# A change to a kernel

A Trainium2 kernel in Tile. Each change is traced through the code before it is run; then its result is given, and at the end why.

## The inputs

From the reference program:

~~~python
D_MODEL = 1024
BATCH = 1
SEQ = 256
DEPTH = 2
N_A_LAYERS = DEPTH // 2
N_B_LAYERS = DEPTH - N_A_LAYERS
DN_HEADS = 8
DN_HEAD_K = 128
DN_HEAD_V = 128
DN_CONV = 4
DN_CHUNK = 64
DN_KEY_WIDTH = DN_HEADS * DN_HEAD_K
DN_VAL_WIDTH = DN_HEADS * DN_HEAD_V
DN_QKV_WIDTH = 2 * DN_KEY_WIDTH + DN_VAL_WIDTH
DN_IN_WIDTH = DN_QKV_WIDTH + DN_VAL_WIDTH + 2 * DN_HEADS
NSA_HEADS = 16
NSA_KV_GROUPS = 4
NSA_HEAD_DIM = 64
NSA_REP = NSA_HEADS // NSA_KV_GROUPS
NSA_WIDTH = NSA_HEADS * NSA_HEAD_DIM
N_BRANCH = 3
CMP_BLOCK = 32
CMP_STRIDE = 16
CMP_HIDDEN = 128
SEL_BLOCK = 64
SEL_TOPK = 16
WINDOW = 512
Q_BLOCK = 128
FORCED_SCORE = 1.0e4
NSA_IN_WIDTH = NSA_WIDTH + N_BRANCH * NSA_WIDTH + N_BRANCH * NSA_HEADS
SHARED_KV_WIDTH = N_BRANCH * 2 * NSA_KV_GROUPS * NSA_HEAD_DIM
ROPE_THETA = 10000.0
NORM_EPS = 1e-6
DEEPNORM_ALPHA = (2.0 * DEPTH) ** 0.25
DEEPNORM_BETA = (8.0 * DEPTH) ** -0.25
kernel_name = 'yoco_gdn_nsa_deepnorm_hybrid'
~~~

The reference program's inputs, by name, type and shape:

~~~text
x: float32 [1, 256, 1024]
a_w_in: float32 [1, 1024, 4112]
a_conv_w: float32 [1, 4, 3072]
a_a_log: float32 [1, 8]
a_dt_bias: float32 [1, 8]
a_norm_w: float32 [1, 128]
a_w_out: float32 [1, 1024, 1024]
a_ln_w: float32 [1, 1024]
a_ln_b: float32 [1, 1024]
s_w_kv: float32 [1024, 1536]
s_pe_k: float32 [32, 64]
s_pe_v: float32 [32, 64]
s_w1_k: float32 [32, 64, 128]
s_w2_k: float32 [128, 64]
s_w1_v: float32 [32, 64, 128]
s_w2_v: float32 [128, 64]
b_w_in: float32 [1, 1024, 4144]
b_w_out: float32 [1, 1024, 1024]
b_ln_w: float32 [1, 1024]
b_ln_b: float32 [1, 1024]
~~~

## The kernel

This version passes the check below.

~~~python
import math
from contextlib import ExitStack
import numpy as np
import concourse.bass as bass
import concourse.tile as tile
from concourse import mybir
from concourse._compat import with_exitstack
F32 = mybir.dt.float32
F32R = mybir.dt.float32r
BF16 = mybir.dt.bfloat16
AF = mybir.ActivationFunctionType
ALU = mybir.AluOpType
AX = mybir.AxisListType
PSUM = bass.MemoryType.PSUM
P = 128
T = 256
D = 1024
NH = 8
SQRT2 = float((2.0 * 2) ** 0.25)
EPS = 1e-6
UNIT = 129 * 128
NRAW, NSPL, AHEAD, NPOOL, NWARM = 3, 8, 3, 320, 10
NEG = -1e30
C_ID, C_TRI, C_SUF, C_M16, C_BLK, NCON_A = 0, 128, 256, 384, 512, 520
C_CM0, C_CM1, C_ROW, C_BD, C_ROPE, C_KC, NCON_B = 0, 272, 544, 548, 552, 1064, 1192
def make_consts():
    c = np.zeros((P, NCON_A), np.float32)
    p = np.arange(P)[:, None]
    f = np.arange(P)[None, :]
    c[:, C_ID:C_ID + P] = p == f
    c[:, C_TRI:C_TRI + P] = p <= f
    c[:, C_SUF:C_SUF + P] = p > f
    c[:, C_M16:C_M16 + P] = (p // 32 == f // 32) & (p % 32 < 16) & (f % 32 >= 16)
    c[:, C_BLK:C_BLK + 8] = p // 16 == np.arange(8)[None, :]
    ca = c
    c = np.zeros((P, NCON_B), np.float32)
    cm = np.where(f <= p, np.float32(0), np.float32(NEG))
    n = np.arange(16)[None, :]
    for off, t in ((C_CM0, p), (C_CM1, p + P)):
        c[:, off:off + P] = cm
        c[:, off + P:off + 2 * P] = cm
        c[:, off + 256:off + 272] = np.where((n < 15) & (16 * n + 31 <= t), np.float32(0), np.float32(NEG))
    c[:, C_ROW:C_ROW + 1] = p >= 31
    c[:32, C_BD:C_BD + 2] = p[:32] // 16 == np.arange(2)[None, :]
    half = 32
    inv = (10000.0 ** (-np.arange(half, dtype=np.float64) / half)).astype(np.float32)
    def tab(pos):
        ang = pos.astype(np.float32)[:, None] * inv[None, :]
        co, si = np.cos(ang).astype(np.float32), np.sin(ang).astype(np.float32)
        return np.concatenate([co, co], 1), np.concatenate([-si, si], 1)
    for t in range(2):
        co, si = tab(np.arange(P) + t * P)
        s = np.float32(64 ** -0.5)
        for i, a in enumerate((co * s, si * s, co, si)):
            o = C_ROPE + (t * 4 + i) * 64
            c[:, o:o + 64] = a
    co, si = tab(np.minimum(np.arange(16) * 16 + 31, 255))
    for i, a in enumerate((co, si)):
        a = np.concatenate([a.T, a.T], 0)
        c[:, C_KC + i * 64:C_KC + (i + 1) * 64] = np.tile(a, (1, 4))
    return ca, c
@with_exitstack
def trunk(ctx: ExitStack, tc: tile.TileContext, I: dict, out: bass.AP, dbg=None):
    nc = tc.nc
    V, S, G, PE = nc.vector, nc.scalar, nc.gpsimd, nc.tensor
    cp = ctx.enter_context(tc.tile_pool(name="cp", bufs=1))
    ring = ctx.enter_context(tc.tile_pool(name="ring", bufs=4))
    xp_ = ctx.enter_context(tc.tile_pool(name="xp", bufs=1))
    sm = ctx.enter_context(tc.tile_pool(name="sm", bufs=2))
    dr = ctx.enter_context(tc.tile_pool(name="dr", bufs=1, space=bass.MemoryType.DRAM))
    pj = ctx.enter_context(tc.tile_pool(name="pj", bufs=2, space=PSUM))
    ph = ExitStack()
    pg = ph.enter_context(tc.tile_pool(name="pg", bufs=6, space=PSUM))
    b8 = ph.enter_context(tc.tile_pool(name="b8", bufs=8))
    b4 = ph.enter_context(tc.tile_pool(name="b4", bufs=3))
    wk = ph.enter_context(tc.tile_pool(name="wk", bufs=3))
    def big(name, shape, dt=F32):
        return b8.tile(shape, dt, tag="b8", name=name)
    def xtile(tag, name, dt=F32R, shape=(P, 8, T)):
        return xp_.tile(list(shape), dt, tag=tag, name=name)
    def bank(name):
        return pg.tile([P, 512], F32, tag="pg", name=name)
    def pjb(name):
        return pj.tile([P, 512], F32, tag="pj", name=name)
    def dump(name, ap):
        if dbg is not None and name in dbg:
            nc.sync.dma_start(dbg[name], ap)
    order = ([("wqkv", i) for i in range(24)] + [("wz", i) for i in range(8)] +
             [("wo", i) for i in range(8)] + [("skv", i) for i in range(4, 12)] +
             [("skv", i) for i in range(0, 4)] + [("bq", i) for i in range(4)] +
             [("w1", i) for i in range(4)] + [("bq", i) for i in range(4, 8)] +
             [("bz", i) for i in range(24)] + [("bo", i) for i in range(8)])
    index = {k: i for i, k in enumerate(order)}
    raws, splits = {}, {}
    state = {"l": 0, "s": 0}
    def load_to(n):
        while state["l"] < min(n, len(order)):
            k = order[state["l"]]
            t = ring.tile([P, 1024], F32, tag="raw", name=f"raw_{k[0]}_{k[1]}", bufs=NRAW)
            nc.sync.dma_start(t, I[k[0]][k[1]])
            raws[k] = t
            state["l"] += 1
    def split_to(n):
        while state["s"] < min(n, len(order)):
            load_to(state["s"] + NRAW)
            k = order[state["s"]]
            state["s"] += 1
            if k[0] == "w1":
                continue
            r = raws[k]
            h = ring.tile([P, 1024], F32R, tag="whi", name=f"hi_{k[0]}_{k[1]}", bufs=NSPL)
            l = ring.tile([P, 1024], F32R, tag="wlo", name=f"lo_{k[0]}_{k[1]}", bufs=NSPL)
            S.copy(h, r)
            for e, c in ((G, slice(0, NPOOL)), (V, slice(NPOOL, 1024))):
                e.tensor_tensor(l[:, c], r[:, c], h[:, c].bitcast(F32), op=ALU.subtract)
            splits[k] = (h, l)
    def get(k):
        split_to(index[k] + AHEAD)
        return raws[k] if k[0] == "w1" else splits[k]
    def fm_part(ps, k, half, ah, al_):
        wh, wl = get(k)
        wh = wh.rearrange("p (k f) -> p k f", k=8)
        wl = wl.rearrange("p (k f) -> p k f", k=8)
        for kt in range(4 * half, 4 * half + 4):
            PE.matmul(ps[:, 0:T], wh[:, kt, :], ah[:, kt, :], start=kt == 0, stop=False)
            PE.matmul(ps[:, 0:T], wh[:, kt, :], al_[:, kt, :], start=False, stop=False)
            PE.matmul(ps[:, 0:T], wl[:, kt, :], ah[:, kt, :], start=False, stop=kt == 7)
    def proj_fm(k, ah, al_, name):
        ps = pjb(name)
        for half in range(2):
            fm_part(ps, k, half, ah, al_)
        return ps
    def tm_part(ps, k, part, t, ah, al_):
        wh, wl = get(k)
        wh = wh.rearrange("p (k f) -> p k f", k=2)
        wl = wl.rearrange("p (k f) -> p k f", k=2)
        tt = slice(t * P, (t + 1) * P)
        for k4 in range(2):
            kt = part * 2 + k4
            PE.matmul(ps, ah[:, kt, tt], wh[:, k4, :], start=kt == 0, stop=False)
            PE.matmul(ps, al_[:, kt, tt], wh[:, k4, :], start=False, stop=False)
            PE.matmul(ps, ah[:, kt, tt], wl[:, k4, :], start=False, stop=kt == 7)
    fills = []
    def fill(n):
        for _ in range(n):
            if fills:
                fills.pop(0)()
    def add_tm(w, c, ts_, ah, al_, done):
        pst = {}
        def unit(part, t):
            if part == 0:
                pst[t] = pjb(f"p{w}{c}{t}")
            tm_part(pst[t], (w, 4 * c + part), part, t, ah, al_)
            if part == 3:
                done(c, t, pst[t])
        for part in range(4):
            for t in ts_:
                fills.append(lambda part=part, t=t: unit(part, t))
    xT = big("xT", [P, 8, T])
    wba = cp.tile([P, 8, 16], F32, name="wba")
    nc.scalar.dma_start(wba, I["wba"])
    for q in range(4):
        nc.sync.dma_start(xT[:, 2 * q:2 * q + 2, :], I["xT"][:, 2 * q:2 * q + 2, :])
    load_to(1)
    al = cp.tile([P, 2, NH], F32, name="al")
    nc.scalar.dma_start(al, I["al"].partition_broadcast(P))
    con = cp.tile([P, NCON_A], F32, name="con")
    nc.gpsimd.dma_start(con, I["ca"])
    cw = cp.tile([P, 24, 4], F32, name="cw")
    nc.gpsimd.dma_start(cw, I["cw"])
    load_to(2)
    nw = cp.tile([P, 1], F32, name="nw")
    nc.gpsimd.dma_start(nw, I["nw"])
    ident = con[:, C_ID:C_ID + P]
    tri = con[:, C_TRI:C_TRI + P]
    ones = cp.tile([P, 1], F32, name="ones")
    V.memset(ones, 1.0)
    mhalf = cp.tile([P, 16], F32, name="mhalf")
    G.memset(mhalf, -0.5)
    phalf = cp.tile([P, 16], F32, name="phalf")
    G.memset(phalf, 0.5)
    xh = xtile("xh", "xh")
    xl = xtile("xl", "xl")
    for q in range(4):
        c = slice(2 * q, 2 * q + 2)
        S.copy(xh[:, c, :], xT[:, c, :])
        V.tensor_tensor(xl[:, c, :], xT[:, c, :], xh[:, c, :].bitcast(F32), op=ALU.subtract)
    gps = bank("gps")
    warm = wk.tile([P, 512], BF16, tag="w1", name="warm", bufs=6)
    V.memset(warm, 0.0)
    wps = pjb("warm")
    for _ in range(NWARM):
        PE.matmul(wps, warm[:, 0:P], warm, start=True, stop=True)
    for kt in range(8):
        PE.matmul(gps[0:16, T:2 * T], wba[:, kt, :], xT[:, kt, :], start=kt == 0, stop=kt == 7)
    split_to(2)
    ba = wk.tile([16, T], F32, tag="w1", name="ba", bufs=6)
    V.tensor_copy(ba, gps[0:16, T:2 * T])
    for t in range(2):
        PE.transpose(gps[:, t * 16:(t + 1) * 16], ba[:, t * P:(t + 1) * P], ident[0:16, 0:16])
    lg = gps[:, 0:32].rearrange("p (t a h) -> p t a h", t=2, a=2)
    ea = cp.tile([P, NH], F32, name="ea")
    S.activation(ea, al[:, 0, :], AF.Exp)
    beta = cp.tile([P, 2, NH], F32, name="beta")
    S.activation(beta, lg[:, :, 0, :], AF.Exp, scale=-1.0)
    V.tensor_scalar_add(beta, beta, 1.0)
    V.reciprocal(beta, beta)
    s_ = cp.tile([P, 2, NH], F32, name="s_")
    V.tensor_tensor(s_, lg[:, :, 1, :], al[:, 1:2, :].to_broadcast([P, 2, NH]), op=ALU.add)
    na = cp.tile([P, 2, NH], F32, name="na")
    V.tensor_scalar(na, s_, -1.0, None, op0=ALU.mult)
    V.tensor_tensor(na, na, s_, op=ALU.min)
    e_ = cp.tile([P, 2, NH], F32, name="e_")
    S.activation(e_, na, AF.Exp)
    y_ = cp.tile([P, 2, NH], F32, name="y_")
    V.tensor_scalar_add(y_, e_, 2.0)
    V.reciprocal(y_, y_)
    V.tensor_tensor(y_, y_, e_, op=ALU.mult)
    y2 = cp.tile([P, 2, NH], F32, name="y2")
    V.tensor_tensor(y2, y_, y_, op=ALU.mult)
    po = cp.tile([P, 2, NH], F32, name="po")
    V.tensor_scalar(po, y2, 1.0 / 17.0, None, op0=ALU.mult)
    for k in (15, 13, 11, 9, 7, 5, 3):
        V.scalar_tensor_tensor(po, po, 1.0 / k, y2, op0=ALU.add, op1=ALU.mult)
    V.scalar_tensor_tensor(po, po, 1.0, y_, op0=ALU.add, op1=ALU.mult)
    V.tensor_scalar(s_, s_, 0.0, None, op0=ALU.max)
    V.scalar_tensor_tensor(po, po, 2.0, s_, op0=ALU.mult, op1=ALU.add)
    g = cp.tile([P, 2, NH], F32, name="g")
    for t in range(2):
        V.scalar_tensor_tensor(g[:, t, :], po[:, t, :], -1.0, ea, op0=ALU.mult, op1=ALU.mult)
    dump("g", g)
    dump("beta", beta)
    cps = bank("cps")
    gc = cp.tile([P, 24], F32, name="gc")
    def decay():
        PE.matmul(cps[:, 0:16], tri, g.rearrange("p t h -> p (t h)"), start=True, stop=True)
        PE.matmul(cps[:, 16:24], con[:, C_SUF:C_SUF + P], g[:, 0, :], start=True, stop=True)
        V.tensor_copy(gc, cps[:, 0:24])
        for q in range(2):
            hs = slice(4 * q, 4 * q + 4)
            rows = [bank(f"gr{q}{t}") for t in range(2)]
            for t in range(2):
                for h in range(4):
                    PE.matmul(rows[t][:, h * P:(h + 1) * P], g[:, t, 4 * q + h:4 * q + h + 1].to_broadcast([P, P]),
                              tri, start=True, stop=True)
            for h in range(4):
                hh = 4 * q + h
                r0, r1 = rows[0][:, h * P:(h + 1) * P], rows[1][:, h * P:(h + 1) * P]
                V.tensor_scalar(E1[:, hh, 0:P], r0, gc[:, hh:hh + 1], 0.0, op0=ALU.subtract, op1=ALU.min)
                V.tensor_scalar(E1[:, hh, P:T], r1, gc[:, 16 + hh:17 + hh], 0.0, op0=ALU.add, op1=ALU.min)
                V.tensor_scalar(E2[:, hh, :], r1, gc[:, 8 + hh:9 + hh], 0.0, op0=ALU.subtract, op1=ALU.min)
            S.activation(E1[:, hs, :], E1[:, hs, :], AF.Exp)
            S.activation(E2[:, hs, :], E2[:, hs, :], AF.Exp)
            trib = tri[:, None, :].to_broadcast([P, 4, P])
            G.tensor_tensor(E1[:, hs, 0:P], E1[:, hs, 0:P], trib, op=ALU.mult)
            G.tensor_tensor(E2[:, hs, :], E2[:, hs, :], trib, op=ALU.mult)
    E1 = big("E1", [P, NH, T])
    E2 = b4.tile([P, NH, P], F32, tag="b4", name="E2")
    def conv_silu(ps, hd, dst):
        y = wk.tile([P, T], F32, tag="w1", name=f"cv{hd}", bufs=6)
        S.activation(y, ps[:, 0:T], AF.Copy, scale=cw[:, hd, 3:4])
        for i in (2, 1, 0):
            s = 3 - i
            V.scalar_tensor_tensor(y[:, s:], ps[:, 0:T - s], cw[:, hd, i:i + 1], y[:, s:],
                                   op0=ALU.mult, op1=ALU.add)
        S.activation(dst, y, AF.Silu)
    kf = big("kf", [P, NH, T])
    MT1 = big("MT1", [P, NH, T])
    MT2 = b4.tile([P, NH, P], F32, tag="b4", name="MT2")
    AT1, AT2 = E1, E2
    ssk = cp.tile([P, NH, 2], F32, name="ssk")
    sb = cp.tile([P, NH, 2], F32, name="sb")
    nk = cp.tile([P, NH, 2], F32, name="nk")
    scrM = dr.tile([2 * NH * UNIT], F32, name="scrM")
    scrX = dr.tile([2, P, 256], F32, name="scrX")
    def diag_ap(t):
        return bass.AP(tensor=t.tensor, offset=t.offset, ap=[[16 * 128 + 16, 128], [128, 16], [1, 16]])
    def post_k(h):
        kk = bank(f"kk{h}")
        PE.matmul(kk[:, 0:T], kf[:, h, 0:P], kf[:, h, :], start=True, stop=True)
        PE.matmul(kk[:, T:T + P], kf[:, h, P:T], kf[:, h, P:T], start=True, stop=True)
        for t in range(2):
            dg = wk.tile([P, P], F32, tag="w1", name=f"dg{h}{t}", bufs=6)
            V.tensor_tensor_reduce(out=dg, in0=kk[:, t * T:t * T + P], in1=ident, scale=1.0, scalar=0.0,
                                   op0=ALU.mult, op1=ALU.add, accum_out=ssk[:, h, t:t + 1])
        V.tensor_scalar_add(ssk[:, h, :], ssk[:, h, :], EPS)
        G.tensor_tensor(nk[:, h, :], ssk[:, h, :], phalf[:, 0:2], op=ALU.pow)
        V.reciprocal(sb[:, h, :], ssk[:, h, :])
        V.tensor_tensor(sb[:, h, :], sb[:, h, :], beta[:, :, h], op=ALU.mult)
        V.scalar_tensor_tensor(MT1[:, h, :], kk[:, 0:T], sb[:, h, 0:1], E1[:, h, :], op0=ALU.mult, op1=ALU.mult)
        V.scalar_tensor_tensor(MT2[:, h, :], kk[:, T:T + P], sb[:, h, 1:2], E2[:, h, :],
                               op0=ALU.mult, op1=ALU.mult)
        if h % 4 == 3:
            for t in range(2):
                src = MT1[:, h - 3:h + 1, 0:P] if t == 0 else MT2[:, h - 3:h + 1, :]
                d = bass.AP(tensor=scrM.tensor, offset=scrM.offset + (t * NH + h - 3) * UNIT,
                            ap=[[128, 128], [UNIT, 4], [1, 128]])
                nc.gpsimd.dma_start(d, src)
    Vt = big("Vt", [P, 2, NH, P])
    vfs = {}
    def post_v(h):
        vt = bank(f"vt{h}")
        for t in range(2):
            PE.transpose(vt[:, t * P:(t + 1) * P], vfs[h][:, t * P:(t + 1) * P], ident)
        for t in range(2):
            S.activation(Vt[:, t, h, :], vt[:, t * P:(t + 1) * P], AF.Copy, scale=nk[:, h, t:t + 1])
    for h in range(NH):
        ps = proj_fm(("wqkv", 2 * h), xh, xl, f"pv{h}")
        if h == 0:
            decay()
        else:
            post_k(h - 1)
        vfs[h] = wk.tile([P, T], F32, tag="w1", name=f"vf{h}", bufs=6)
        conv_silu(ps, 2 * NH + h, vfs[h])
        ps = proj_fm(("wqkv", 2 * h + 1), xh, xl, f"pk{h}")
        if h:
            post_v(h - 1)
        conv_silu(ps, h, kf[:, h, :])
    ya = wk.tile([P, 2, 16, 16], F32, tag="Y", name="ya", bufs=4)
    yb = wk.tile([P, 2, 16, 16], F32, tag="Y", name="yb", bufs=4)
    Bd, Xs, XsT, fs_ = ya[:, 0], ya[:, 1], yb[:, 0], yb[:, 1]
    G.memset(Xs, 0.0)
    for r in range(16):
        G.memset(Xs[:, r, r:r + 1], 1.0)
    Xc = wk.tile([P, 2, 16, 16], F32, tag="Y", name="Xc", bufs=4)
    X = [None, None]
    blk = con[:, C_BLK:C_BLK + 8]
    m16 = con[:, C_M16:C_M16 + P][:, None, :].to_broadcast([P, NH, P])
    Ms, Ys = [None, None], {}
    lo, hi = slice(0, 64), slice(64, 128)
    def inv_substitute():
        nc.gpsimd.dma_start(Bd, diag_ap(scrM))
        for r in range(15):
            n = 15 - r
            tm = fs_
            V.tensor_tensor(tm[:, 0:n, 0:r + 1], Bd[:, r, r + 1:16].unsqueeze(2).to_broadcast([P, n, r + 1]),
                            Xs[:, r:r + 1, 0:r + 1].to_broadcast([P, n, r + 1]), op=ALU.mult)
            V.tensor_tensor(Xs[:, r + 1:16, 0:r + 1], Xs[:, r + 1:16, 0:r + 1], tm[:, 0:n, 0:r + 1],
                            op=ALU.subtract)
        V.tensor_copy(XsT, Xs.rearrange("p a b -> p b a"))
        nc.gpsimd.dma_start(scrX[0], Xs.rearrange("p a b -> p (a b)"))
        nc.gpsimd.dma_start(scrX[1], XsT.rearrange("p a b -> p (a b)"))
        for m in range(2):
            nc.gpsimd.dma_start(Xc[:, m], bass.AP(tensor=scrX.tensor, offset=scrX.offset + m * P * 256,
                                                  ap=[[16, 128], [2048, 16], [1, 16]]))
    def inv_expand(t):
        X[t] = big(f"X{t}", [P, 2, NH, P])
        for m in range(2):
            xo = X[t][:, m].rearrange("p u (b i) -> p u b i", b=8)
            V.tensor_tensor(xo, Xc[:, m, t * 8:(t + 1) * 8, None, :].to_broadcast([P, 8, 8, 16]),
                            blk[:, None, :, None].to_broadcast([P, 8, 8, 16]), op=ALU.mult)
        Ms[t] = b4.tile([P, NH, P], F32, tag="b4", name=f"Ms{t}")
        G.tensor_tensor(Ms[t], MT1[:, :, 0:P] if t == 0 else MT2, m16, op=ALU.mult)
    def inv_y16(t, q):
        yp = bank(f"yp{t}{q}")
        for h in range(4):
            PE.matmul(yp[:, h * P:(h + 1) * P], Ms[t][:, 4 * q + h, :], X[t][:, 0, 4 * q + h, :],
                      start=True, stop=True)
        Ys[t, q] = wk.tile([P, 4, P], F32, tag="Y", name=f"Y{t}{q}", bufs=4)
        S.copy(Ys[t, q].rearrange("p a b -> p (a b)"), yp)
    def inv_x16(t, q):
        Y = Ys[t, q]
        x1p = bank(f"x1p{t}{q}")
        x2p = bank(f"x2p{t}{q}")
        for h in range(4):
            PE.matmul(x1p[:, h * P:(h + 1) * P], X[t][:, 1, 4 * q + h, :], Y[:, h, :], start=True, stop=True)
            PE.matmul(x2p[:, h * P:(h + 1) * P], Y[:, h, :], X[t][:, 1, 4 * q + h, :], start=True, stop=True)
        for m, pp in ((0, x1p), (1, x2p)):
            xx = X[t][:, m, 4 * q:4 * q + 4, :].rearrange("p a b -> p (a b)")
            V.tensor_tensor(xx, xx, pp, op=ALU.subtract)
    def inv_y32(t):
        yp = bank(f"y32{t}")
        for h in range(NH):
            for b in range(2):
                l_, h_ = slice(64 * b, 64 * b + 32), slice(64 * b + 32, 64 * b + 64)
                M_ = MT1[l_, h, h_] if t == 0 else MT2[l_, h, h_]
                PE.matmul(yp[h_, h * 32:(h + 1) * 32], M_, X[t][l_, 0, h, l_], start=True, stop=True)
        Ys[t, 2] = wk.tile([P, NH, 32], F32, tag="Y", name=f"Y32{t}", bufs=4)
        for b in range(2):
            h_ = slice(64 * b + 32, 64 * b + 64)
            S.copy(Ys[t, 2][h_].rearrange("p a b -> p (a b)"), yp[h_, 0:256])
    def inv_x32(t):
        Y = Ys[t, 2]
        xp = bank(f"x32{t}")
        for h in range(NH):
            for b in range(2):
                l_, h_ = slice(64 * b, 64 * b + 32), slice(64 * b + 32, 64 * b + 64)
                PE.matmul(xp[h_, h * 32:(h + 1) * 32], X[t][h_, 1, h, h_], Y[h_, h, :], start=True, stop=True)
                PE.matmul(xp[l_, h * 32:(h + 1) * 32], Y[h_, h, :], X[t][h_, 1, h, h_], start=True, stop=True)
        for b in range(2):
            l_, h_ = slice(64 * b, 64 * b + 32), slice(64 * b + 32, 64 * b + 64)
            S.mul(X[t][h_, 0, :, l_], xp[h_, 0:256].rearrange("p (a b) -> p a b", a=8), -1.0)
            V.tensor_scalar(X[t][l_, 1, :, h_], xp[l_, 0:256].rearrange("p (a b) -> p a b", a=8), -1.0, None,
                            op0=ALU.mult)
    def inv_y64(t):
        yp = bank(f"y64{t}")
        for h in range(NH):
            M_ = MT1[lo, h, hi] if t == 0 else MT2[lo, h, hi]
            PE.matmul(yp[hi, h * 64:(h + 1) * 64], M_, X[t][lo, 0, h, lo], start=True, stop=True)
        Ys[t, 3] = wk.tile([P, NH, 64], F32, tag="Y", name=f"Y64{t}", bufs=4)
        S.copy(Ys[t, 3][hi].rearrange("p a b -> p (a b)"), yp[hi, :])
    def inv_x64(t):
        xp = bank(f"x64{t}")
        for h in range(NH):
            PE.matmul(xp[lo, h * 64:(h + 1) * 64], Ys[t, 3][hi, h, :], X[t][hi, 1, h, hi], start=True, stop=True)
        V.tensor_scalar(X[t][lo, 1, :, hi], xp[lo, :].rearrange("p (a b) -> p a b", a=8), -1.0, None, op0=ALU.mult)
    sqp = cps
    qfs = {}
    def post_q(h):
        qf = qfs[h]
        sq = wk.tile([P, T], F32, tag="w1", name=f"sq{h}", bufs=6)
        S.activation(sq, qf, AF.Square)
        qk = bank(f"qk{h}")
        PE.matmul(qk[:, 0:T], kf[:, h, 0:P], qf, start=True, stop=True)
        PE.matmul(qk[:, T:T + P], kf[:, h, P:T], qf[:, P:T], start=True, stop=True)
        for t in range(2):
            PE.matmul(sqp[:, 32 + t * 8 + h:33 + t * 8 + h], sq[:, t * P:(t + 1) * P], ones, start=True, stop=True)
        V.scalar_tensor_tensor(AT1[:, h, :], qk[:, 0:T], sb[:, h, 0:1], E1[:, h, :], op0=ALU.mult, op1=ALU.mult)
        V.scalar_tensor_tensor(AT2[:, h, :], qk[:, T:T + P], sb[:, h, 1:2], E2[:, h, :],
                               op0=ALU.mult, op1=ALU.mult)
    steps = {2: [lambda: inv_expand(0)], 3: [lambda: inv_expand(1), lambda: inv_y16(0, 0)],
             4: [lambda: inv_y16(0, 1), lambda: inv_x16(0, 0), lambda: inv_y16(1, 0)],
             5: [lambda: inv_x16(0, 1), lambda: inv_y16(1, 1), lambda: inv_x16(1, 0)],
             6: [lambda: inv_y32(0), lambda: inv_x16(1, 1), lambda: inv_x32(0)],
             7: [lambda: inv_y32(1), lambda: inv_y64(0), lambda: inv_x32(1)]}
    for h in range(NH):
        ps = proj_fm(("wqkv", 16 + h), xh, xl, f"pq{h}")
        if h == 0:
            post_k(NH - 1)
            inv_substitute()
        else:
            post_q(h - 1)
        if h == 1:
            post_v(NH - 1)
        qfs[h] = wk.tile([P, T], F32, tag="w1", name=f"qf{h}", bufs=6)
        conv_silu(ps, NH + h, qfs[h])
        for f in steps.get(h, ()):
            f()
    dump("MT1", MT1)
    zs = big("zs", [P, 2, D])
    def z_done(c, t, ps):
        S.activation(zs[:, t, c * 512:(c + 1) * 512], ps, AF.Silu)
    for c in range(2):
        add_tm("wz", c, (0, 1), xh, xl, z_done)
    lnp = {}
    def load_ln(nm, t):
        lnp[nm] = t
        nc.gpsimd.dma_start(t, I[nm].partition_broadcast(P))
    Z1 = Vt
    ops = {}
    def s_z1(q):
        zp = bank(f"z1p{q}")
        for h in range(4):
            PE.matmul(zp[:, h * P:(h + 1) * P], X[0][:, 1, 4 * q + h, :], Vt[:, 0, 4 * q + h, :],
                      start=True, stop=True)
        S.copy(Z1[:, 0, 4 * q:4 * q + 4, :].rearrange("p a b -> p (a b)"), zp)
    def s_lp(q):
        lp = bank(f"lp{q}")
        for h in range(4):
            PE.matmul(lp[:, h * P:(h + 1) * P], MT1[:, 4 * q + h, P:T], Z1[:, 0, 4 * q + h, :], start=True, stop=True)
        v2 = Vt[:, 1, 4 * q:4 * q + 4, :].rearrange("p a b -> p (a b)")
        V.tensor_tensor(v2, v2, lp, op=ALU.subtract)
    def s_z2(q):
        zp = bank(f"z2p{q}")
        for h in range(4):
            PE.matmul(zp[:, h * P:(h + 1) * P], X[1][:, 1, 4 * q + h, :], Vt[:, 1, 4 * q + h, :],
                      start=True, stop=True)
        S.copy(Z1[:, 1, 4 * q:4 * q + 4, :].rearrange("p a b -> p (a b)"), zp)
    def s_o1(q):
        op = ops[0, q] = bank(f"o1{q}")
        for h in range(4):
            PE.matmul(op[:, h * P:(h + 1) * P], AT1[:, 4 * q + h, 0:P], Z1[:, 0, 4 * q + h, :], start=True, stop=True)
    def s_o2(q):
        op = ops[1, q] = bank(f"o2{q}")
        for h in range(4):
            c = slice(h * P, (h + 1) * P)
            PE.matmul(op[:, c], AT1[:, 4 * q + h, P:T], Z1[:, 0, 4 * q + h, :], start=True, stop=False)
            PE.matmul(op[:, c], AT2[:, 4 * q + h, :], Z1[:, 1, 4 * q + h, :], start=False, stop=True)
    rr, ogs = {}, {}
    epsq = cp.tile([P, 2, NH], F32, name="epsq")
    def rms(t, q):
        sq = wk.tile([P, 4, P], F32, tag="Y", name=f"osq{t}{q}", bufs=4)
        S.activation(sq.rearrange("p a b -> p (a b)"), ops[t, q], AF.Square)
        ms = sm.tile([P, 4], F32, tag="ms", name=f"ms{t}{q}")
        V.tensor_reduce(ms, sq, axis=AX.X, op=ALU.add)
        V.scalar_tensor_tensor(ms, ms, 1.0 / 128, epsq[:, t, 4 * q:4 * q + 4], op0=ALU.mult, op1=ALU.add)
        rr[t, q] = sm.tile([P, 4], F32, tag="r", name=f"r{t}{q}", bufs=4)
        G.tensor_tensor(rr[t, q], ms, mhalf[:, 0:4], op=ALU.pow)
    def gate(t, q):
        og = ogs[t, q] = wk.tile([P, 4, P], F32, tag="Y", name=f"og{t}{q}", bufs=4)
        for h in range(4):
            c = (4 * q + h) * P
            V.scalar_tensor_tensor(og[:, h, :], ops[t, q][:, h * P:(h + 1) * P], rr[t, q][:, h:h + 1],
                                   zs[:, t, c:c + P], op0=ALU.mult, op1=ALU.mult)
    def out_t(t, q):
        tp = bank(f"otp{t}{q}")
        for h in range(4):
            PE.transpose(tp[:, h * P:(h + 1) * P], ogs[t, q][:, h, :], ident)
        oh = oTh[:, 4 * q:4 * q + 4, t * P:(t + 1) * P]
        tp3 = tp.rearrange("p (a b) -> p a b", a=4)
        S.activation(oh, tp3, AF.Copy, scale=nw)
        V.scalar_tensor_tensor(oTl[:, 4 * q:4 * q + 4, t * P:(t + 1) * P], tp3, nw, oh.bitcast(F32),
                               op0=ALU.mult, op1=ALU.subtract)
    fill(1)
    post_q(NH - 1)
    V.tensor_scalar(epsq, sqp[:, 32:48].rearrange("p (t h) -> p t h", t=2), EPS, EPS * 128,
                    op0=ALU.add, op1=ALU.mult)
    inv_x64(0)
    inv_y64(1)
    fill(1)
    s_z1(0)
    s_z1(1)
    inv_x64(1)
    fill(1)
    s_lp(0)
    s_lp(1)
    s_o1(0)
    fill(2)
    s_z2(0)
    s_z2(1)
    rms(0, 0)
    fill(2)
    s_o2(0)
    rms(1, 0)
    fill(2)
    gate(0, 0)
    gate(1, 0)
    s_o1(1)
    rms(0, 1)
    fill(2)
    oTh = big("oTh", [P, 8, T], F32R)
    oTl = big("oTl", [P, 8, T], F32R)
    out_t(0, 0)
    s_o2(1)
    rms(1, 1)
    fill(2)
    out_t(1, 0)
    fill(4)
    xt_ = big("xtok", [P, 2, D])
    nc.scalar.dma_start(xt_, I["xtok"])
    lna = big("lna", [P, 2, D])
    load_ln("alw", lna[:, 0, :])
    load_ln("alb", lna[:, 1, :])
    gate(0, 1)
    gate(1, 1)
    dump("Z", Z1)
    def residual_ln(pst, xin, t, w, b, dst):
        st = sm.tile([P, 2, 6], F32, tag="st", name=f"st_{w}{t}")
        for c in range(2):
            cc = slice(c * 512, (c + 1) * 512)
            V.scalar_tensor_tensor(dst[:, cc], xin[:, cc], SQRT2, pst[c], op0=ALU.mult, op1=ALU.add)
            V.bn_stats(st[:, c, :], dst[:, cc])
        mv = sm.tile([P, 2], F32, tag="mv", name=f"mv_{w}{t}")
        V.bn_aggr(mv, st.rearrange("p a b -> p (a b)"))
        V.tensor_scalar_add(mv[:, 1:2], mv[:, 1:2], EPS)
        G.tensor_tensor(mv[:, 1:2], mv[:, 1:2], mhalf[:, 0:1], op=ALU.pow)
        for c in range(2):
            cc = slice(c * 512, (c + 1) * 512)
            V.scalar_tensor_tensor(dst[:, cc], dst[:, cc], mv[:, 0:1], lnp[w][:, cc], op0=ALU.subtract, op1=ALU.mult)
            V.scalar_tensor_tensor(dst[:, cc], dst[:, cc], mv[:, 1:2], lnp[b][:, cc], op0=ALU.mult, op1=ALU.add)
    def transpose_split(src, t, q, dh, dl, nb):
        tp = nb(f"tp_{dh.name}{t}{q}")
        for h in range(4):
            c = (4 * q + h) * P
            PE.transpose(tp[:, h * P:(h + 1) * P], src[:, c:c + P], ident)
        tp3 = tp[:, 0:512].rearrange("p (a b) -> p a b", a=4)
        oh = dh[:, 4 * q:4 * q + 4, t * P:(t + 1) * P]
        S.copy(oh, tp3)
        V.tensor_tensor(dl[:, 4 * q:4 * q + 4, t * P:(t + 1) * P], tp3, oh.bitcast(F32), op=ALU.subtract)
    x1 = xtile("x1", "x1", F32, (P, 2, D))
    x1h = xtile("xh", "x1h")
    x1l = xtile("xl", "x1l")
    po_ = {}
    def o_done(c, t, ps):
        po_[t, c] = ps
        if c == 1:
            residual_ln([po_[t, 0], po_[t, 1]], xt_[:, t, :], t, "alw", "alb", x1[:, t, :])
    for t in range(2):
        for c in range(2):
            add_tm("wo", c, (t,), oTh, oTl, o_done)
    fill(2)
    out_t(0, 1)
    out_t(1, 1)
    fill(2)
    fill(12)
    for q in range(2):
        transpose_split(x1[:, 0, :], 0, q, x1h, x1l, bank)
    dump("x1", x1)
    ph.close()
    ph = ctx.enter_context(ExitStack())
    ps_ = ph.enter_context(tc.tile_pool(name="ps", bufs=2, space=PSUM))
    pt_ = ph.enter_context(tc.tile_pool(name="pt", bufs=1, space=PSUM))
    b8 = ph.enter_context(tc.tile_pool(name="b8b", bufs=2))
    wk = ph.enter_context(tc.tile_pool(name="wkb", bufs=2))
    cb = wk.tile([P, NCON_B], F32, name="cb", bufs=1)
    nc.gpsimd.dma_start(cb, I["cb"])
    w2 = wk.tile([P, 320], F32, name="w2", bufs=1)
    nc.gpsimd.dma_start(w2, I["w2"])
    wg = wk.tile([P, 8, 48], F32, tag="zz0", name="wg", bufs=1)
    nc.gpsimd.dma_start(wg, I["bg"])
    def sbank(name):
        return ps_.tile([P, 2, 512], F32, tag="s", name=name)
    def tbank(name):
        return pt_.tile([P, 512], F32, tag="t", name=name)
    def obank(name):
        return pt_.tile([P, 512], F32, tag="o", name=name)
    def rope(src, n, t, which, name):
        co = cb[:, C_ROPE + (t * 4 + which) * 64:C_ROPE + (t * 4 + which + 1) * 64]
        si = cb[:, C_ROPE + (t * 4 + which + 1) * 64:C_ROPE + (t * 4 + which + 2) * 64]
        s3 = src.rearrange("p (a d) -> p a d", d=64)
        A = wk.tile([P, n, 64], F32, tag="ra", name=f"ra{name}", bufs=6)
        B = wk.tile([P, n, 64], F32, tag="ra", name=f"rb{name}", bufs=6)
        V.tensor_tensor(A, s3, co[:, None, :].to_broadcast([P, n, 64]), op=ALU.mult)
        V.tensor_tensor(B[:, :, 0:32], s3[:, :, 32:64], si[:, None, 0:32].to_broadcast([P, n, 32]), op=ALU.mult)
        V.tensor_tensor(B[:, :, 32:64], s3[:, :, 0:32], si[:, None, 32:64].to_broadcast([P, n, 32]), op=ALU.mult)
        G.tensor_tensor(A, A, B, op=ALU.add)
        res = []
        for q in range(n // 4):
            HL = wk.tile([P, 4, 2, 64], F32R, tag="hl", name=f"hl{name}{q}", bufs=3)
            a4 = A[:, 4 * q:4 * q + 4, :]
            S.copy(HL[:, :, 0, :], a4)
            V.tensor_tensor(HL[:, :, 1, :], a4, HL[:, :, 0, :].bitcast(F32), op=ALU.subtract)
            res.append(HL.rearrange("p a b d -> p a (b d)").bitcast(F32))
        return res
    kh = wk.tile([P, 4, 528], F32R, name="kh", bufs=1)
    kl = wk.tile([P, 4, 528], F32R, name="kl", bufs=1)
    vt_ = wk.tile([P, 2, 2, 4, 65], F32, name="vtok", bufs=1)
    for a in range(2):
        for t in range(2):
            G.memset(vt_[:, a, t, :, 64:65], 1.0)
    kq = []
    def kv_done(c, t, ps):
        kind = c - 1
        S.copy(vt_[:, kind, t, :, 0:64], ps[:, 256:512].rearrange("p (a d) -> p a d", d=64))
        HL, = rope(ps[:, 0:256], 4, t, 2, f"k{kind}{t}")
        kq.append((kind, t, HL))
    def k_post():
        kind, t, HL = kq.pop(0)
        tp = tbank(f"ktp{kind}{t}")
        for g_ in range(4):
            PE.transpose(tp[:, g_ * P:(g_ + 1) * P], HL[:, g_, :], ident)
        tp3 = tp.rearrange("p (a b) -> p a b", a=4)
        c0 = t * 272 + kind * P
        c = slice(c0, c0 + P)
        S.copy(kh[0:64, :, c], tp3[0:64])
        V.tensor_copy(kh[64:128, :, c], tp3[0:64])
        S.copy(kl[0:64, :, c], tp3[64:128])
        V.tensor_copy(kl[64:128, :, c], tp3[64:128])
    for t in range(2):
        for c in (1, 2):
            add_tm("skv", c, (t,), x1h, x1l, kv_done)
    fill(6)
    for q in range(2):
        transpose_split(x1[:, 1, :], 1, q, x1h, x1l, tbank if q else obank)
    k_post()
    fill(4)
    k_post()
    fill(4)
    k_post()
    fill(2)
    C2 = wk.tile([P, 2, 8, 5, 16], F32, tag="zz3", name="C2", bufs=1)
    G.memset(C2[:, :, :, 4, :], 0.0)
    for a, nm in enumerate(("pek", "pev")):
        pe_ = sm.tile([P, 16], F32, tag="pe", name=nm)
        nc.gpsimd.dma_start(pe_, I[nm])
        for m in range(2):
            G.tensor_copy(C2[:, a, :, 4, m], pe_[:, m * 8:(m + 1) * 8])
    for a in range(2):
        for gp in range(2):
            ps = proj_fm(("skv", 2 * a + gp), x1h, x1l, f"pc{a}{gp}")
            pv = ps[:, 0:T].rearrange("p (n m c) -> p m n c", n=16, m=8, c=2)
            for g2 in range(2):
                src = pv[64 * g2:64 * g2 + 64]
                S.copy(C2[0:64, a, :, 2 * gp + g2, :], src[:, :, :, 0])
                V.tensor_copy(C2[64:128, a, :, 2 * gp + g2, :], src[:, :, :, 1])
            if kq:
                k_post()
    hid = wk.tile([P, 2, 4, 16], F32, name="hid", bufs=1)
    G.memset(hid, 0.0)
    vbd = wk.tile([32, 4, 2, 65], F32, name="vbd", bufs=1)
    bd = cb[0:32, C_BD:C_BD + 2]
    def compress(a):
        w1 = [get(("w1", 2 * a + n0)).rearrange("p (m h) -> p m h", m=8) for n0 in range(2)]
        hp = tbank(f"hp{a}") if a else obank(f"hp{a}")
        for m in range(16):
            n0 = m // 8
            PE.matmul(hp[:, 0:75], w1[n0][:, m % 8, :], C2[:, a, m % 8, :, n0:n0 + 15], start=m == 0, stop=m == 15)
        hb = sm.tile([P, 1], F32, tag="hb", name=f"hb{a}")
        V.tensor_copy(hb, hp[:, 60:61])
        S.activation(hid[:, a, :, 0:15], hp[:, 0:60].rearrange("p (g n) -> p g n", g=4), AF.Silu, bias=hb)
    def compressed_k():
        kcp = obank("kcp")
        hk = hid[:, 0].rearrange("p g n -> p (g n)")
        PE.matmul(kcp[:, 0:64], w2[:, 0:128], hk, start=True, stop=True)
        PE.matmul(kcp[:, 64:128], w2[:, 128:256], hk, start=True, stop=True)
        kc = sm.tile([P, 64], F32, tag="kc", name="kc")
        kc2 = sm.tile([P, 64], F32, tag="kc2", name="kc2")
        V.tensor_tensor(kc, kcp[:, 0:64], cb[:, C_KC:C_KC + 64], op=ALU.mult)
        V.tensor_tensor(kc2, kcp[:, 64:128], cb[:, C_KC + 64:C_KC + 128], op=ALU.mult)
        V.tensor_tensor(kc, kc, kc2, op=ALU.add)
        kc3 = kc.rearrange("p (g n) -> p g n", g=4)
        S.copy(kh[:, :, 256:272], kc3)
        V.tensor_tensor(kl[:, :, 256:272], kc3, kh[:, :, 256:272].bitcast(F32), op=ALU.subtract)
    def compressed_v():
        vcp = tbank("vcp")
        for g_ in range(4):
            hr = sm.tile([P, 2, 16], F32, tag="hr", name=f"hr{g_}")
            G.tensor_copy(hr, hid[:, 1, g_:g_ + 1, :].to_broadcast([P, 2, 16]))
            PE.matmul(vcp[0:32, g_ * 64:(g_ + 1) * 64], hr.rearrange("p a b -> p (a b)"), w2[:, 256:320],
                      start=True, stop=True)
        for g_ in range(4):
            V.tensor_tensor(vbd[:, g_, :, 0:64], vcp[0:32, None, g_ * 64:(g_ + 1) * 64].to_broadcast([32, 2, 64]),
                            bd[:, :, None].to_broadcast([32, 2, 64]), op=ALU.mult)
        G.tensor_copy(vbd[:, :, :, 64], bd[:, None, :].to_broadcast([32, 4, 2]))
    qT = [b8.tile([P, 8, T], F32R, tag="b8", name=f"qT{i}") for i in range(2)]
    qq = []
    def q_done(c, t, ps):
        for q, HL in enumerate(rope(ps, 8, t, 0, f"q{c}{t}")):
            qq.append((c, t, q, HL))
    def q_post():
        c, t, q, HL = qq.pop(0)
        tp = tbank(f"qtp{c}{t}{q}")
        for h in range(4):
            PE.transpose(tp[:, h * P:(h + 1) * P], HL[:, h, :], ident)
        S.copy(qT[c][:, 4 * q:4 * q + 4, t * P:(t + 1) * P], tp.rearrange("p (a b) -> p a b", a=4))
    zz = {}
    def bz_done(c, t, ps):
        i = 2 * t + c // 3
        if i not in zz:
            zz[i] = wk.tile([P, 1536], F32, tag=f"zz{i}", name=f"zz{i}", bufs=1)
        th = wk.tile([P, 512], F32, tag="ra", name=f"th{c}{t}", bufs=6)
        S.activation(th, ps, AF.Tanh, scale=0.5)
        V.scalar_tensor_tensor(zz[i][:, (c % 3) * 512:(c % 3 + 1) * 512], th, 1.0, ps, op0=ALU.add, op1=ALU.mult)
    def zview(t, c0, n):
        i, o = c0 // 1536, c0 % 1536
        return zz[2 * t + i][:, o:o + n]
    add_tm("bq", 0, (0, 1), x1h, x1l, q_done)
    fill(4)
    compress(0)
    fill(2)
    compress(1)
    compressed_k()
    fill(2)
    compressed_v()
    add_tm("bq", 1, (0, 1), x1h, x1l, q_done)
    for i in range(4):
        fill(2)
        q_post()
    for c in range(6):
        add_tm("bz", c, (0, 1), x1h, x1l, bz_done)
    for i in range(4):
        fill(1)
        q_post()
    wgh = wk.tile([P, 8, 48], F32R, tag="zz2", name="wgh", bufs=1)
    wgl = wk.tile([P, 8, 48], F32R, tag="zz1", name="wgl", bufs=1)
    S.copy(wgh, wg)
    V.tensor_tensor(wgl, wg, wgh.bitcast(F32), op=ALU.subtract)
    gt = cp.tile([P, 2, 48], F32, name="gt")
    for t in range(2):
        ps = obank(f"pgt{t}")
        for kt in range(8):
            tt = slice(t * P, (t + 1) * P)
            PE.matmul(ps[:, 0:48], x1h[:, kt, tt], wgh[:, kt, :], start=kt == 0, stop=False)
            PE.matmul(ps[:, 0:48], x1l[:, kt, tt], wgh[:, kt, :], start=False, stop=False)
            PE.matmul(ps[:, 0:48], x1h[:, kt, tt], wgl[:, kt, :], start=False, stop=kt == 7)
        S.activation(gt[:, t, :], ps[:, 0:48], AF.Exp, scale=-1.0)
        V.tensor_scalar(gt[:, t, :], gt[:, t, :], 1.0, 2.0, op0=ALU.add, op1=ALU.mult)
        V.reciprocal(gt[:, t, :], gt[:, t, :])
    g0 = gt[:, 0, :].rearrange("p (h b) -> p h b", b=3)[:, :, 0]
    V.tensor_scalar(g0, g0, cb[:, C_ROW:C_ROW + 1], None, op0=ALU.mult)
    ob = [wk.tile([P, D], F32, tag="ob", name=f"ob{t}") for t in range(2)]
    units = []
    for g_ in range(4):
        units += [(0, 4 * g_ + 2 * i) for i in range(2)]
        units += [(1, 4 * g_ + i) for i in range(4)]
    U = {}
    def scores(u):
        t, h = u
        sp = sbank(f"s{t}{h}")
        for j in range(2):
            hh = h + j if t == 0 else h
            lq = qT[hh // 8][:, hh % 8, t * P:(t + 1) * P]
            n = 272 if t == 0 or j == 0 else 256
            c0 = 272 if t == 1 and j == 1 else 0
            for i, kk in enumerate((kh, kl)):
                PE.matmul(sp[:, j, 0:n], lq, kk[:, hh // 4, c0:c0 + n], start=i == 0, stop=i == 1)
        U[u] = [sp]
    def softmax(u):
        t, h = u
        sp = U[u][0]
        cm = cb[:, C_CM0:C_CM0 + 272] if t == 0 else cb[:, C_CM1:C_CM1 + 272]
        if t == 0:
            V.tensor_tensor(sp[:, :, 0:272], sp[:, :, 0:272], cm[:, None, :].to_broadcast([P, 2, 272]), op=ALU.add)
        else:
            V.tensor_tensor(sp[:, 1, 0:256], sp[:, 1, 0:256], cm[:, 0:256], op=ALU.add)
            V.tensor_tensor(sp[:, 0, 256:272], sp[:, 0, 256:272], cm[:, 256:272], op=ALU.add)
        mx = sm.tile([P, 6], F32, tag="mx", name=f"mx{t}{h}", bufs=4)
        pt = wk.tile([P, 2, 2, P], F32, tag="hl", name=f"pt{t}{h}", bufs=3)
        Pc = U[u + ("c",)]
        s4 = sp[:, :, 0:256].rearrange("p j (b k) -> p j b k", b=2)
        if t == 0:
            V.tensor_reduce(mx[:, 0:4].rearrange("p (j b) -> p j b", j=2), s4, axis=AX.X, op=ALU.max, negate=True)
            V.tensor_reduce(mx[:, 4:6], sp[:, :, 256:272], axis=AX.X, op=ALU.max, negate=True)
            for j in range(2):
                for b in range(2):
                    S.activation(pt[:, j, b, :], s4[:, j, b, :], AF.Exp, bias=mx[:, 2 * j + b:2 * j + b + 1])
                S.activation(Pc[:, j, :], sp[:, j, 256:272], AF.Exp, bias=mx[:, 4 + j:5 + j])
        else:
            V.tensor_reduce(mx[:, 0:2], s4.rearrange("p j b k -> p b j k"), axis=AX.XY, op=ALU.max, negate=True)
            V.tensor_reduce(mx[:, 4:5], sp[:, 0, 256:272], axis=AX.X, op=ALU.max, negate=True)
            for b in range(2):
                S.activation(pt[:, :, b, :], s4[:, :, b, :], AF.Exp, bias=mx[:, b:b + 1])
            S.activation(Pc[:, h % 2, :], sp[:, 0, 256:272], AF.Exp, bias=mx[:, 4:5])
        U[u].append(pt)
    def transposes(u):
        t, h = u
        pt = U[u][1]
        tp = tbank(f"ptp{t}{h}")
        for j in range(2):
            for b in range(2):
                PE.transpose(tp[:, (2 * j + b) * P:(2 * j + b + 1) * P], pt[:, j, b, :], ident)
        PT = wk.tile([P, 2, 2, P], F32, tag="ra", name=f"PT{t}{h}", bufs=6)
        (S.copy if U["n"] % 2 else V.tensor_copy)(PT.rearrange("p a b c -> p (a b c)"), tp)
        U["n"] += 1
        U[u].append(PT)
    def readout(t, h):
        g_ = h // 4
        last = U[(t, h) if t == 0 else (t, h + 1)][0]
        PE.transpose(last[0:32, 1, 272:400], U[t, h, "c"].rearrange("p a b -> p (a b)"), ident)
        PcT = wk.tile([32, P], F32, tag="PcT", name=f"PcT{t}{h}", bufs=2)
        S.copy(PcT, last[0:32, 1, 272:400])
        op = obank(f"op{t}{h}")
        o3 = op[:, 0:390].rearrange("p (r b d) -> p r b d", r=2, b=3)
        for r in range(2):
            PT = U[0, h][2] if t == 0 else U[1, h + r][2]
            for b in range(2):
                if t == 0:
                    PE.matmul(o3[:, r, 1 + b, :], PT[:, r, b, :], vt_[:, b, 0, g_, :], start=True, stop=True)
                else:
                    for j in range(2):
                        PE.matmul(o3[:, r, 1 + b, :], PT[:, j, b, :], vt_[:, b, j, g_, :], start=j == 0, stop=j == 1)
        PE.matmul(o3[:, :, 0, :], PcT, vbd[:, g_, :, :], start=True, stop=True)
        rc = sm.tile([P, 2, 3], F32, tag="rc", name=f"rc{t}{h}")
        V.reciprocal(rc, o3[:, :, :, 64])
        V.tensor_tensor(rc, rc, gt[:, t, h * 3:h * 3 + 6].rearrange("p (r b) -> p r b", b=3), op=ALU.mult)
        W = wk.tile([P, 2, 3, 64], F32, tag="W", name=f"W{t}{h}", bufs=2)
        for r in range(2):
            G.tensor_tensor(W[:, r], zview(t, (h + r) * 192, 192).rearrange("p (b d) -> p b d", b=3),
                            rc[:, r, :, None].to_broadcast([P, 3, 64]), op=ALU.mult)
        V.tensor_tensor(W, W, o3[:, :, :, 0:64], op=ALU.mult)
        o_ = ob[t][:, h * 64:h * 64 + 128].rearrange("p (r d) -> p r d", r=2)
        G.tensor_tensor(o_, W[:, :, 0, :], W[:, :, 1, :], op=ALU.add)
        G.tensor_tensor(o_, o_, W[:, :, 2, :], op=ALU.add)
    U["n"] = 0
    for t in range(2):
        for h in range(0, 16, 2):
            U[t, h, "c"] = None
    def start(u):
        t, h = u
        if t == 0 or h % 2 == 0:
            U[t, h, "c"] = wk.tile([P, 2, 16], F32, tag="Pc", name=f"Pc{t}{h}", bufs=4)
        elif t == 1:
            U[t, h, "c"] = U[t, h - 1, "c"]
        scores(u)
    fill(12)
    n = len(units)
    for i in range(n + 2):
        if i < n:
            start(units[i])
            fill(1)
        if 1 <= i <= n:
            transposes(units[i - 1])
        if i < n:
            softmax(units[i])
        if i >= 2:
            t, h = units[i - 2]
            if t == 0:
                readout(t, h)
            elif h % 2:
                readout(t, h - 1)
        fill(1)
    fill(len(fills))
    dump("ob0", ob[0])
    bTh = xtile("xh", "bTh")
    bTl = xtile("xl", "bTl")
    pb_ = {}
    load_ln("blw", wk.tile([P, 1536], F32, tag="zz0", name="blw", bufs=1)[:, 0:D])
    load_ln("blb", wk.tile([P, 1536], F32, tag="zz1", name="blb", bufs=1)[:, 0:D])
    def bo_done(c, t, ps):
        pb_[t, c] = ps
        if c == 1:
            yo = wk.tile([P, D], F32, tag="ob", name=f"yo{t}")
            residual_ln([pb_[t, 0], pb_[t, 1]], x1[:, t, :], t, "blw", "blb", yo)
            nc.sync.dma_start(out[t * P:(t + 1) * P, :], yo)
    for t in range(2):
        for q in range(2):
            transpose_split(ob[t], t, q, bTh, bTl, tbank if q else obank)
        for c in range(2):
            add_tm("bo", c, (t,), bTh, bTl, bo_done)
        fill(8)
def _fm(w, cols, n):
    a = w[:, cols].reshape(8, P, n, P)
    return np.ascontiguousarray(a.transpose(2, 1, 0, 3)).reshape(n, P, 1024)
def _tm(w, cols, n):
    a = w[:, cols].reshape(4, 2, P, n, 512)
    return np.ascontiguousarray(a.transpose(3, 0, 2, 1, 4)).reshape(4 * n, P, 1024)
def layout(inp):
    A = {k: np.asarray(v) for k, v in inp.items()}
    x = A["x"][0]
    w = A["a_w_in"][0]
    r = np.arange
    o = {}
    o["xT"] = x.T.reshape(8, P, T).transpose(1, 0, 2)
    o["xtok"] = x.reshape(2, P, D).transpose(1, 0, 2)
    vk = [r(b + P * h, b + P * h + P) for h in range(NH) for b in (2048, 1024)]
    o["wqkv"] = _fm(w, np.concatenate(vk + [r(1024)]), 24)
    o["wz"] = _tm(w, r(3072, 4096), 2)
    o["wba"] = w[:, 4096:4112].reshape(8, P, 16).transpose(1, 0, 2)
    cw = A["a_conv_w"][0].reshape(4, 24, P)
    cw = cw[:, np.concatenate([r(8, 16), r(0, 8), r(16, 24)])]
    o["cw"] = cw.transpose(2, 1, 0)
    o["al"] = np.stack([A["a_a_log"][0], A["a_dt_bias"][0]])
    o["nw"] = A["a_norm_w"][0].reshape(P, 1)
    o["wo"] = _tm(A["a_w_out"][0], r(1024), 2)
    o["alw"], o["alb"] = A["a_ln_w"][0], A["a_ln_b"][0]
    o["blw"], o["blb"] = A["b_ln_w"][0], A["b_ln_b"][0]
    kv = A["s_w_kv"]
    o["skv"] = np.concatenate([_fm(kv, r(512), 4), _tm(kv, r(512, 1536), 2)])
    o["w1"] = np.concatenate([A[k].reshape(2, 8, 2, 64, 128).transpose(0, 2, 3, 1, 4).reshape(2, P, 1024)
                              for k in ("s_w1_k", "s_w1_v")])
    for k in ("k", "v"):
        o["pe" + k] = A["s_pe_" + k].reshape(16, 2, 64).transpose(1, 2, 0).reshape(P, 16)
    w2 = A["s_w2_k"]
    sw = np.concatenate([w2[:, 32:], w2[:, :32]], 1)
    o["w2"] = np.concatenate([w2, w2, sw, sw, A["s_w2_v"]], 1)
    b = A["b_w_in"][0]
    o["bq"] = _tm(b, r(1024), 2)
    zc = 1024 + r(3072).reshape(3, 16, 64).transpose(1, 0, 2).reshape(-1)
    o["bz"] = _tm(b, zc, 6)
    gcols = 4096 + r(48).reshape(3, 16).T.reshape(-1)
    o["bg"] = b[:, gcols].reshape(8, P, 48).transpose(1, 0, 2)
    o["bo"] = _tm(A["b_w_out"][0], r(1024), 2)
    o["ca"], o["cb"] = make_consts()
    return {k: np.ascontiguousarray(v) for k, v in o.items()}
def kernel(**inputs):
    import concourse.bacc as _bacc
    import concourse.tile as _tile
    from concourse.bass_utils import run_bass_kernel_spmd as _run
    nc = _bacc.Bacc("TRN2", target_bir_lowering=False, num_devices=1)
    arrays, aps = {}, {}
    for name, a in layout(inputs).items():
        arrays[f"in_{name}"] = a
        aps[name] = nc.dram_tensor(f"in_{name}", a.shape, mybir.dt.from_np(a.dtype), kind="ExternalInput").ap()
    out = nc.dram_tensor("out_0", (T, D), F32, kind="ExternalOutput").ap()
    with _tile.TileContext(nc) as tc:
        trunk(tc, aps, out)
    r = _run(nc, [arrays], core_ids=[0])
    return np.asarray(r.results[0]["out_0"]).reshape(1, T, D)
~~~

## The check

Each version is built for the chip and then run in the instruction-level simulator with its race detector on. The run must end, and the outputs must be finite and agree with the reference within bounds. A version can fail by a data race, a semaphore race, a deadlock, NaN or inf, wrong values, a read of memory that it has not written, or a refusal by the build. The simulator fills memory that was never written with NaN and refuses most reads of bytes that still belong to an earlier tile. Tile gives a tile its slot at its first write; tiles of one tag take their slots in the order in which the code first writes them, while other ready work may be reordered; a deadlock over slots is found when the kernel is built.

## Change 1, to the kernel above

~~~diff
--- before.py
+++ after.py
@@ -243,17 +243,19 @@
                 for h in range(4):
                     PE.matmul(rows[t][:, h * P:(h + 1) * P], g[:, t, 4 * q + h:4 * q + h + 1].to_broadcast([P, P]),
                               tri, start=True, stop=True)
-            for h in range(4):
-                hh = 4 * q + h
-                r0, r1 = rows[0][:, h * P:(h + 1) * P], rows[1][:, h * P:(h + 1) * P]
-                V.tensor_scalar(E1[:, hh, 0:P], r0, gc[:, hh:hh + 1], 0.0, op0=ALU.subtract, op1=ALU.min)
-                V.tensor_scalar(E1[:, hh, P:T], r1, gc[:, 16 + hh:17 + hh], 0.0, op0=ALU.add, op1=ALU.min)
-                V.tensor_scalar(E2[:, hh, :], r1, gc[:, 8 + hh:9 + hh], 0.0, op0=ALU.subtract, op1=ALU.min)
+            r3 = [r.rearrange("p (h i) -> p h i", h=4) for r in rows]
+            def col(o):
+                return gc[:, o + 4 * q:o + 4 * q + 4, None].to_broadcast([P, 4, P])
+            V.tensor_tensor(E1[:, hs, 0:P], r3[0], col(0), op=ALU.subtract)
+            V.tensor_tensor(E1[:, hs, P:T], r3[1], col(16), op=ALU.add)
+            V.tensor_tensor(E2[:, hs, :], r3[1], col(8), op=ALU.subtract)
+        for q in range(2):
+            hs = slice(4 * q, 4 * q + 4)
             S.activation(E1[:, hs, :], E1[:, hs, :], AF.Exp)
             S.activation(E2[:, hs, :], E2[:, hs, :], AF.Exp)
-            trib = tri[:, None, :].to_broadcast([P, 4, P])
-            G.tensor_tensor(E1[:, hs, 0:P], E1[:, hs, 0:P], trib, op=ALU.mult)
-            G.tensor_tensor(E2[:, hs, :], E2[:, hs, :], trib, op=ALU.mult)
+            for e in (E1[:, hs, 0:P], E2[:, hs, :]):
+                G.affine_select(e, e, pattern=[[0, 4], [1, P]], base=0, channel_multiplier=-1,
+                                compare_op=ALU.is_ge, fill=0.0)
     E1 = big("E1", [P, NH, T])
     E2 = b4.tile([P, NH, P], F32, tag="b4", name="E2")
     def conv_silu(ps, hd, dst):
~~~

### Trace

1. The diff, in order.
 - Inside `decay()`, 12 `V.tensor_scalar` calls per `q`, each with a subtract or add and a fused `min` with 0.0, become three `V.tensor_tensor` calls. They read `rows[0]` and `rows[1]` (PSUM tag "pg") as `[P, 4, 128]` and `gc` as a broadcast column, and write `E1` and `E2`.
 - A helper `col(o)` takes 4 columns of `gc` from `o + 4*q`.
 - The two Exp activations per `q` move into a second loop over `q`, with `hs` rebuilt there.
 - The two GpSimd multiplies by `trib` become two in-place `G.affine_select` calls with pattern `[[0, 4], [1, P]]`, multiplier -1, `is_ge` and fill 0.0.
 - No tag, pool, DMA or explicit semaphore changes.

2. Are the columns of `gc` the same? `cps[:, 0:16]` is the product of `tri` with `g` flattened as (t h), so columns 0..7 are tile 0, columns 8..15 are tile 1, and columns 16..23 come from `C_SUF`. The old code read `gc[:, hh]`, `gc[:, 16 + hh]` and `gc[:, 8 + hh]` with `hh = 4q + h`. The new code at q=0 reads 0:4, 16:20 and 8:12. At q=1 it reads 4:8, 20:24 and 12:16. The last index, 24, equals the tile's width. Subtract, add and subtract are paired as before. `col` is called inside the same trip in which it is defined, so its `q` is the current one.

3. Shapes. `r.rearrange("p (h i) -> p h i", h=4)` on a 512-column bank gives `[128, 4, 128]`. Head h occupies columns h*128..h*128+127, where the matmul wrote `rows[t][:, h * P:(h + 1) * P]`. `E1[:, hs, 0:P]`, `E1[:, hs, P:T]` and `E2[:, hs, :]` are each `[128, 4, 128]`. `gc[:, a:b, None]` is `[128, 4, 1]`, broadcast to the same shape. All 512 columns of each bank have been written by four matmuls before the read.

4. Are the operands legal? Each new Vector instruction has one PSUM tensor (`r3`) and one SBUF tensor (`gc`). The Trainium skill's PSUM page allows at most one PSUM tensor input to a VectorE instruction, and that holds here. The outputs are fp32 in SBUF. All operands start at partition 0, so no pair starts in different quadrants. `affine_select` on GpSimd touches only `E1` and `E2`, both SBUF from `b8` and `b4`, so the no-PSUM rule is kept.

5. Does the selection keep the same triangle? The value is `0 + (-1)*p + 0*h + 1*f = f - p`, kept where it is at least 0. `tri` is `p <= f`. At p=0 every f is kept. At p=64, f=64..127 is kept. At p=127 only f=127 is kept. This equals the old mask for all four heads. `E1[:, hs, P:T]` was unmasked before and remains so.

6. Slots of "pg", which has six. First written: `gps`, `cps`, `gr00`, `gr01`, `gr10`, `gr11`, exactly six. `gps` is last read by the `beta` and `s_` instructions, which do not depend on `decay()`. Each pair of rows ends with the three Vector reads, none of which needs a later bank. Then `kk0` can take a free slot. Moving the Exps to a second loop holds no PSUM, since they read only SBUF. No slot cycle appears.

7. Ordering of the moved instructions. Exp for q=0 reads `E1[:, 0:4, :]`, written by Vector in the first loop. The select for q=0 follows that Exp, and `post_k` reads `E1[:, h, :]` afterwards. These are tile accesses whose semaphores are generated from access history, across Vector, Scalar and GpSimd. `e` as both input and output is elementwise at identical addresses, as the old `G.tensor_tensor(E1..., E1..., trib)` was. The `decay()` call happens at h == 0 of the later loop, after `E1` and `E2` are bound.

8. Does the lost `min` change kept values? `g` is -po*ea, hence not positive. For f ≥ p the difference G_f - G_p is a sum of non-positive terms. On the diagonal the two sums come from separate matmuls, so a positive rounding remainder of fp32 size is possible, and Exp of it is 1 plus that remainder. `r1 + gc[16+hh]` adds two non-positive sums. The kept half therefore agrees with the old one up to rounding.

9. What of the dropped half? For f < p the difference is minus a sum of up to 127 values of g, so it is positive. At p=127, f=0 an average decay of 0.7 per step gives about 89, and Exp in fp32 overflows above about 88.7. Infinity in `E1[:, hh, 0:P]` or `E2` is then possible, depending on `al` and the projection. The values of `a_a_log` and `a_dt_bias` are not printed, so the size stays open.

10. Would such an infinity spread? With the old multiply by a 0/1 mask, inf*0 would be NaN. The new instruction chooses between the element and `fill=0.0`, so an infinity outside the triangle is replaced before any consumer. `post_k`, `post_q`, `MT1`, `MT2`, `AT1` and `AT2` all read after the select. Nothing reads the region between Exp and the select. What remains is only whether an intermediate infinity is itself reported. The Trainium skill does not say, and the stated condition is on the outputs.

11. Weighing. Indices, shapes, the triangle and bank counts agree with the old code, and no ordering is lost. The riskiest access is the unclamped Exp over the discarded triangle. The line that closes it is `G.affine_select(e, e, ... fill=0.0)`, which substitutes rather than multiplies. The residual risk is an infinity caught on the way, which rests on unseen inputs. The forecast is a pass, with that as the leading alternative.

Verdict before the run: it passes the check (chance of passing: 64 in 100).

### Result

The version produced NaN or inf.

~~~text
NonfiniteError: dt.float32@E1_195_set+1024:[[2048, 128], [1, 1024]]_acted has 1268 nonfinite elements, 0.9674072265625%
~~~

## Trying a fix

Step 9 found this overflow. Offset 1024 is head 4 × 256, so the named write is the q=1 Exp into E1: 1268 of 128 × 1024 elements. The repair restores the bound of 0.0 before Exp; E2 lost the same `min` and gets it too.

~~~diff
--- before.py
+++ after.py
@@ -252,4 +252,6 @@
         for q in range(2):
             hs = slice(4 * q, 4 * q + 4)
+            V.tensor_scalar(E1[:, hs, :], E1[:, hs, :], 0.0, None, op0=ALU.min)
+            V.tensor_scalar(E2[:, hs, :], E2[:, hs, :], 0.0, None, op0=ALU.min)
             S.activation(E1[:, hs, :], E1[:, hs, :], AF.Exp)
             S.activation(E2[:, hs, :], E2[:, hs, :], AF.Exp)
~~~

The two in-place Vector instructions give Exp the same arguments as the old fused `min`, at most 0.0, so every result lies between 0 and 1. They read and write only SBUF, add no tile and take no bank. The grouped reads and the second loop stay. The remaining risk is `affine_select`, whose result the failed run may not have reached; its triangle matches `tri` by the arithmetic, so a pass is likely. Chance of passing: 93 in 100.

The patched version passed the check.

The pass confirms that bounding Exp's argument closes the fault and that both `affine_select` calls keep the right half. It does not show that E2 overflowed, as no run tested its clamp alone; the patched version was not run on a chip. It cures the fault and adds no excess order. It gives up part of the reduction: two Vector instructions per `q` return, making five where there were 12. No further place needs mending.

## Why change 1 failed

The deciding rule is that a nonfinite result of an activation fails, even if a later select would replace it; it comes from the printed check's "NaN or inf" and from the message, which reports an activation's result. Before the change, `op1=ALU.min` with 0.0 kept these results at or below 1. By the code, `fill=0.0` would replace the infinities before any reader, so a chip would likely give correct values; that is not run.

The trace in hindsight. Step 10 went wrong. It found the infinity harmless to consumers, then closed on "the stated condition is on the outputs". The printed check does ask for finite outputs, but it also lists "NaN or inf" among the failures without tying it to an output.

Step 9 had the mechanism and a sound count: 127*0.7 is about 89. It left the size open because the decay inputs are not printed. The printed code still gave a sign: the removed clamp bounded exactly these arguments, and `ea` is itself an exponential that multiplies every step of up to 127.

Step 11 ranked the infinity as a residual risk, although no line of the change bounded the argument. Steps 2 to 6 hold. The patched version does not by itself test step 8's view that the kept half agrees up to rounding, since it clamps that half as well.

To carry over. When a change removes a clamp ahead of Exp and relies on a mask after it, bound the argument over the discarded entries too, because this check rejects an infinity in the activation's result even if a later select would replace it.
